# A change to a kernel

A Trainium2 kernel in Tile. Each change is traced through the code before it is run; then its result is given, and at the end why.

## The inputs

From the reference program:

~~~python
D_MODEL = 2048
BATCH = 1
SEQ = 1024
DEPTH = 1
DEC_BATCH = 8
DEC_SEQ = 1
PAST_LEN = 4096
PAGE_SIZE = 128
ATT_HEADS = 8
ATT_KV_HEADS = 2
ATT_HEAD_DIM = 128
ATT_WIDTH = ATT_HEADS * ATT_HEAD_DIM
ATT_KV_WIDTH = ATT_KV_HEADS * ATT_HEAD_DIM
ATT_SCALE = ATT_HEAD_DIM ** -0.5
IDX_HEADS = 16
IDX_DIM = 64
IDX_SCALE = (IDX_HEADS * IDX_DIM) ** -0.5
TOPK_MAX = 256
Q_BLOCK = 128
ML_HEADS = 4
ML_QK_DIM = 128
ML_V_DIM = 256
ML_WIDTH = ML_HEADS * ML_V_DIM
ML_CHUNK = 64
MIX_WIDTH = ATT_WIDTH + ML_WIDTH
RMS_EPS = 1e-6
IN_SIZES = (ATT_WIDTH, ATT_KV_WIDTH, ATT_KV_WIDTH, IDX_HEADS * IDX_DIM, IDX_DIM, IDX_HEADS, ATT_WIDTH,
            ML_HEADS * ML_QK_DIM, ML_HEADS * ML_QK_DIM, ML_WIDTH, ML_HEADS, ML_HEADS, ML_WIDTH, ML_WIDTH)
IN_WIDTH = sum(IN_SIZES)
kernel_name = "hymba_dsa_mlstm_decoder_step"
_drawn_inputs = setup_inputs
def setup_inputs(seed: int = 0) -> dict:
    key = jax.random.key(seed)
    ks = jax.random.split(key, 20)
    n_pages = PAST_LEN // PAGE_SIZE
    used = DEC_BATCH * n_pages
    n_pool = used + max(1, used // 4)
    f32 = jnp.float32
    page_table = jax.random.permutation(ks[0], n_pool)[:used].reshape(DEC_BATCH, n_pages).astype(jnp.int32)
    return {
        'x_prompt': jax.random.normal(ks[1], (BATCH, SEQ, D_MODEL), f32),
        'x_sample': jax.random.normal(ks[2], (DEC_BATCH, DEC_SEQ, D_MODEL), f32),
        'cache_k': jax.random.normal(ks[3], (DEPTH, n_pool, PAGE_SIZE, ATT_KV_HEADS, ATT_HEAD_DIM), f32),
        'cache_v': jax.random.normal(ks[4], (DEPTH, n_pool, PAGE_SIZE, ATT_KV_HEADS, ATT_HEAD_DIM), f32),
        'cache_idx_k': jax.random.normal(ks[5], (DEPTH, n_pool, PAGE_SIZE, IDX_DIM), f32),
        'state_C': 0.1 * jax.random.normal(ks[6], (DEPTH, DEC_BATCH, ML_HEADS, ML_V_DIM, ML_QK_DIM), f32),
        'state_n': 0.5 * jax.random.normal(ks[7], (DEPTH, DEC_BATCH, ML_HEADS, ML_QK_DIM), f32),
        'state_m': jax.random.normal(ks[8], (DEPTH, DEC_BATCH, ML_HEADS), f32),
        'page_table': page_table,
        'norm_w': 1.0 + 0.01 * jax.random.normal(ks[9], (DEPTH, D_MODEL), f32),
        'w_in': jax.random.normal(ks[10], (DEPTH, D_MODEL, IN_WIDTH), f32) * D_MODEL ** -0.5,
        'b_igate': 0.1 * jax.random.normal(ks[11], (DEPTH, ML_HEADS), f32),
        'b_fgate': 3.0 + 0.1 * jax.random.normal(ks[12], (DEPTH, ML_HEADS), f32),
        'ml_norm_w': 1.0 + 0.01 * jax.random.normal(ks[13], (DEPTH, ML_WIDTH), f32),
        'w_out': jax.random.normal(ks[14], (DEPTH, MIX_WIDTH, D_MODEL), f32) * MIX_WIDTH ** -0.5,
        'final_norm_w': 1.0 + 0.01 * jax.random.normal(ks[15], (D_MODEL,), f32),
    }
def setup_inputs(seed=0):
    import zlib
    import numpy as np
    out = dict(_drawn_inputs(seed))
    spreads = {}
    factors = {'norm_w': 3.364,
     'ml_norm_w': 200.0,
     'final_norm_w': 161.337,
     'b_igate': 2.965,
     'cache_k': 3.484,
     'cache_v': 3.563,
     'cache_idx_k': 3.615}
    for name, (base, spread) in spreads.items():
        noise = np.random.default_rng([zlib.crc32(name.encode()), seed]).standard_normal(out[name].shape)
        drawn = base * np.exp(spread * noise) if base else spread * noise
        out[name] = __import__('jax').numpy.asarray(drawn.astype(out[name].dtype))
    for name, factor in factors.items():
        out[name] = (out[name] * factor).astype(out[name].dtype)
    return out
~~~

## The kernel

This version passes the check below. Parts that the changes do not touch are left out, as marked.

~~~python
from contextlib import ExitStack
import numpy as np
import concourse.bass as bass
import concourse.tile as tile
from concourse import bacc, mybir
F32 = mybir.dt.float32
F32R = mybir.dt.float32r
BF16 = mybir.dt.bfloat16
I32 = mybir.dt.int32
AF = mybir.ActivationFunctionType
OP = mybir.AluOpType
AX = mybir.AxisListType
PSUM = bass.MemoryType.PSUM
D = 2048
S = 1024
NB = 8
# ... lines 17 to 36 left out
T_MV = 9
T_AK = 17
T_AV = 19
T_AQ = 21
T_MQ = 29
T_MK = 33
T_G = 37
T_AZ = 53
NT = 61
T_PRE = 58
# ... lines 47 to 81 left out
class Job:
    def __init__(self, name, start, end, weight, gen, *conds):
        self.name, self.start, self.end, self.weight, self.gen, self.conds = name, start, end, weight, gen, conds
class Lane:
# ... lines 86 to 89 left out
        self.done = set()
# ... lines 91 to 108 left out
    def step(self, now, amount=1.0):
        self.now = now
        self.debt -= amount
        while self.debt < 0:
            if self.cur is None and not self._ready():
                self.debt = 0.0
                return
            self.debt += self._next()
    def ensure(self, name):
        while name not in self.done:
            assert self.cur is not None or self.jobs, name
            self._next()
def body(tc, A, stop=None):
    nc = tc.nc
    V, SC, G, PE, SY = nc.vector, nc.scalar, nc.gpsimd, nc.tensor, nc.sync
    ctx = ExitStack()
    fix = ctx.enter_context(tc.tile_pool(name="fix", bufs=1))
    psj = ctx.enter_context(tc.tile_pool(name="psj", bufs=1, space=PSUM))
    psg = ctx.enter_context(tc.tile_pool(name="psg", bufs=5, space=PSUM))
    wst = ctx.enter_context(tc.tile_pool(name="wst", bufs=3))
# ... lines 129 to 135 left out
    def spin(n):
        p = psg.tile([128, 512], F32, name="bank")
        for _ in range(n):
            PE.matmul(p[:, :256], cmask[:, :128], cmask, start=True, stop=True)
    onesf = fix.tile([128, 128], F32, name="onesf")
    V.memset(onesf, 1.0)
    early = ExitStack()
    ear = early.enter_context(tc.tile_pool(name="ear", bufs=1, side="right"))
# ... lines 144 to 148 left out
    idxs = ear.tile([128, NB, 2], I32, name="idxs")
# ... lines 150 to 154 left out
    dec = fix.tile([128, T_G, NB], F32, name="dec")
    rstd = fix.tile([128, R], F32, name="rstd")
    pin = tc.keep_in_program_order
# ... lines 158 to 175 left out
    def wload(src, cols, pool, raws, bufs, tag=""):
# ... lines 177 to 179 left out
        def load(s, queue=SY):
            return queue.dma_start(raw[:, s, :cols], src[:, s])
# ... lines 182 to 185 left out
    def wsplit(src, cols, pool, raws, bufs, tie=False, tag=""):
        H, L, load, cast = wload(src, cols, pool, raws, bufs, tag)
# ... lines 188 to 192 left out
    evctx = ExitStack()
    evp = evctx.enter_context(tc.tile_pool(name="evp", bufs=6))
    xctx = ExitStack()
    xp = xctx.enter_context(tc.tile_pool(name="xp", bufs=1))
    xH = [xp.tile([128, R], F32R, name=f"xH{k}") for k in range(KT)]
    xL = [xp.tile([128, R], F32R, name=f"xL{k}") for k in range(KT)]
    def row_rstd(accs, out, n, r, tie=False):
        m = (n + 127) // 128
        p = bank()
        for c in range(m):
            w = min(128, n - c * 128)
            for x, acc in enumerate(accs):
                m1 = PE.matmul(p[:w, c:c + 1], acc[:, c * 128:c * 128 + w], onesf[:, 0:1],
# ... lines 206 to 214 left out
        G.tensor_tensor(r[:, :m], r[:, :m], mhalf.to_broadcast([128, m]), OP.pow)
        yield
        for c4 in range(0, m, 4):
            p = bank()
            n4 = min(512, n - c4 * 128)
            for c in range(c4, min(m, c4 + 4)):
                w = min(128, n - c * 128)
                m1 = PE.transpose(p[:, (c - c4) * 128:(c - c4) * 128 + w], r[:w, c:c + 1].to_broadcast([w, 128]),
# ... lines 223 to 227 left out
    x0ctx = ExitStack()
    x0 = x0ctx.enter_context(tc.tile_pool(name="x0", bufs=3))
# ... lines 230 to 234 left out
    def xbegin():
# ... lines 236 to 241 left out
        for _, _, load, _ in ws:
# ... lines 243 to 246 left out
        for _, _, load, _ in ws:
# ... lines 248 to 279 left out
    def chunks(t):
        return CHQ if T_IQ <= t < T_MV else CH
    def load_norms(t):
        j = t - T_AZ
        out = []
        for c0, cn in CH:
            cp = min(cn, S - c0)
            rb = evp.tile([128, CN], F32, name="ev")
            SY.dma_start(rb[:, :cp], rcS[j // 4][j % 4, c0:c0 + cp].partition_broadcast(128))
            out.append(rb)
        return out
    def evac(t, ps, cols, pool=None, norms=None):
# ... lines 292 to 294 left out
        for c, (c0, cn) in enumerate(chs):
            if full is not None:
                e = full[:cols, c0:c0 + cn]
            elif t < T_MV:
# ... lines 299 to 301 left out
            if T_MK <= t < T_G:
# ... lines 303 to 306 left out
            if t < T_G and c + 1 == len(chs):
                G.tensor_copy(dec[:cols, t, :], e[:, cp:cn])
            if t == T_MISC:
                pass
            elif t < T_MV:
# ... lines 312 to 316 left out
                for z in range(2):
                    for x, hl in enumerate((H, L)):
# ... lines 319 to 327 left out
            elif t < T_AQ:
# ... lines 329 to 331 left out
            elif t < T_MQ:
                j = t - T_AQ
                SY.dma_start(aqS[j // 4][(j % 4) * 128:(j % 4 + 1) * 128, c0:c0 + cp], e[:, :cp])
            elif t < T_G:
                j = t - T_MQ
# ... lines 337 to 349 left out
            elif t < T_AZ and (t - T_G) % 2 == 0:
                j = 8 + (t - T_G) // 2
# ... lines 352 to 354 left out
            elif t < T_AZ:
                j = 8 + (t - T_G) // 2
# ... lines 357 to 361 left out
                G.tensor_tensor(e, sg, e, OP.mult)
                G.tensor_tensor(s2, s2, e, OP.mult)
                SY.dma_start(gateS[j * 128:(j + 1) * 128, c0:c0 + cn], s2)
            else:
                late.append((c0, cn, cp, e))
        for c, (c0, cn, cp, e) in enumerate(late):
# ... lines 368 to 374 left out
            G.tensor_tensor(e, e, rb, OP.mult)
# ... lines 376 to 387 left out
    def index_weights(ev):
        for b4 in range(2):
            p = bank().rearrange("p (a b) -> p a b", a=4)
            for j in range(4):
                c0 = (b4 * 4 + j) * 128
                PE.transpose(p[:, j, :NMISC], ev[:NMISC, c0:c0 + 128], ident[:NMISC, :NMISC])
# ... lines 394 to 397 left out
    def job_index(groups):
        with tc.tile_pool(name="ix", bufs=2) as px:
# ... lines 400 to 415 left out
            for blocks in groups:
                n = len(blocks)
                Sv = []
                for i in blocks:
                    W = (i + 1) * 128
                    s = px.tile([128, S], F32, name="s")
                    Sv.append(s)
                    for h in range(16):
                        qi = qis[nq]
                        for c0, cn in cuts(W):
                            p = bank()
                            for x in range(2):
                                PE.matmul(p[:, :cn], qi[:, h % 4, :], ki[x][:, c0:c0 + cn], start=(x == 0), stop=(x == 1))
# ... lines 429 to 456 left out
                for q, i in enumerate(blocks):
# ... lines 458 to 462 left out
                for q, i in enumerate(blocks):
# ... lines 464 to 467 left out
                    tops.append(px.tile([128, S], BF16, name="qi", bufs=2))
# ... lines 469 to 471 left out
                for bit in range(30, -1, -1):
                    pin(V.tensor_scalar(cand, Tt, 1 << bit, None, OP.bitwise_or))
                    W0, W1 = ((i + 1) * 128 for i in blocks)
                    src = tops if bit >= 16 else Sv
                    V.tensor_scalar(junk2[:, :W1], src[1][:, :W1], cand[:, 1:2].bitcast(F32), None, OP.is_ge)
                    SC.activation(junk2[:, :W1], junk2[:, :W1], AF.Copy, accum_out=cnt[:, 1:2])
                    if bit >= 16:
                        V.tensor_scalar(junk[:, :W0], src[0][:, :W0], cand[:, 0:1].bitcast(F32), None, OP.is_ge)
                        SC.activation(junk[:, :W0], junk[:, :W0], AF.Copy, accum_out=cnt[:, 0:1])
                    else:
                        V.tensor_scalar(junk[:, :W0], src[0][:, :W0], cand[:, 0:1].bitcast(F32), None,
# ... lines 483 to 486 left out
                del tops, src
# ... lines 488 to 490 left out
                for q, i in enumerate(blocks):
# ... lines 492 to 506 left out
    def job_att():
        vctx.close()
        early.close()
        blocks = [(0, i) for i in range(7, -1, -1)] + [(1, i) for i in range(8)]
        pairs = [(g, i, hp) for g, i in blocks for hp in range(2)]
        with tc.tile_pool(name="at", bufs=2) as pa:
# ... lines 513 to 520 left out
            def load_v(g):
                vt = []
                for x in range(2):
                    vt.append(pa.tile([128, 512], F32, name="pP", bufs=6))
                    SY.dma_start(vt[x], avS[g][:, x * 512:x * 512 + 512])
                return vt
            def split_v(vt):
                vH, vL = (pa.tile([128, 8, 128], F32R, name=f"v{x}", bufs=1) for x in "HL")
                for b4 in range(2):
                    p = bank().rearrange("p (a b) -> p a b", a=4)
                    for j in range(4):
                        PE.transpose(p[:, j, :], vt[b4][:, j * 128:j * 128 + 128], ident)
# ... lines 533 to 552 left out
            def scores(pair, x, S2):
# ... lines 554 to 560 left out
                for hh in range(2):
# ... lines 562 to 564 left out
                    for z, (a_, b_) in enumerate(((qH, kH), (qH, kL), (qL, kH))):
                        PE.matmul(p[:, :cn], a_[:, h, :], b_[:, c0:c0 + cn], start=(z == 0), stop=(z == 2))
# ... lines 567 to 569 left out
                    S2["P"][hh].append(P)
            def soft(pair, S2):
                g, i, hp = pair
                cs = cuts((i + 1) * 128)
                for hh in range(2):
# ... lines 575 to 578 left out
                    for x, (c0, cn) in enumerate(cs):
# ... lines 580 to 584 left out
            def start():
                return {"st": [pa.tile([128, 6], F32, name="st", bufs=4) for _ in range(2)], "P": [[], []]}
            def groups(pair):
# ... lines 588 to 590 left out
                n0 = sum((k2 + kn) * 128 <= cs[0][1] for k2, kn in gs)
                return gs[:n0], gs[n0:]
            def values(pair, S2, gs):
# ... lines 594 to 597 left out
                for k2, kn in gs:
                    pt = bank()
                    for kk in range(kn):
                        c0 = (k2 + kk) * 128
                        x = int(c0 >= cs[0][1])
                        for hh in range(2):
                            PE.transpose(pt[:, kk * 256 + hh * 128:kk * 256 + hh * 128 + 128],
# ... lines 605 to 609 left out
                    for kk in range(kn):
                        ks_ = slice(kk * 256, kk * 256 + 256)
                        for z, (a_, b_) in enumerate(((vH, pH), (vH, pL), (vL, pH))):
                            PE.matmul(oT[:, :256], a_[:, k2 + kk, :], b_[:, ks_],
                                      start=(k2 + kk == 0 and z == 0), stop=(k2 + kk == i and z == 2))
            cost = [1.0 + (i + 1) * 0.5 for _, i, _ in pairs]
# ... lines 616 to 622 stand in the diff
            now = start()
            scores(pairs[0], 0, now)
            scores(pairs[0], 1, now)
            soft(pairs[0], now)
            yield 2
            for n, pair in enumerate(pairs):
# ... lines 629 to 655 left out
                if nxt is None or nxt[0] != g:
                    p = bank()
                    PE.transpose(p[:32, :128], cur["rc"].rearrange("p h i -> p (h i)"), ident)
# ... lines 659 to 668 left out
    def job_gates():
        gT = fix.tile([128, 3, 32], F32, name="gT")
        mlc["gT"] = gT
        with tc.tile_pool(name="gt", bufs=1) as pg:
# ... lines 673 to 699 left out
            for x in range(2):
                PE.transpose(pe[:1, x * 32:x * 32 + 32], e2[:, x:x + 1], ident[:32, :32])
# ... lines 702 to 711 left out
            PE.transpose(pc[:32, 0:1], mm[:, 0].rearrange("p h c -> p (h c)"), ident[:1, :1])
# ... lines 713 to 726 left out
            for x, src in enumerate((g, t2, b)):
                PE.transpose(p[:, x, :32], src, ident[:32, :32])
            V.tensor_copy(gT, p[:, 0:3, :32])
            yield 500
    def job_ml():
        gT = mlc["gT"]
        with tc.tile_pool(name="ml", bufs=2) as pm:
# ... lines 734 to 745 left out
            def load(c, h0):
# ... lines 747 to 750 left out
                SY.dma_start(rb.rearrange("p x h t -> p (x h t)"),
                             rowS[c, h0 // 2].rearrange("x h t -> (x h t)").partition_broadcast(128))
# ... lines 753 to 765 left out
            def prep(c, h0, qk, vT, dk, d, qt):
                pS = bank().rearrange("p (a b) -> p a b", a=4)
                for hh in range(2):
                    PE.matmul(pS[:, hh, :], qk[:, 2 + hh, :], qk[:, hh, :], start=True, stop=True)
                for hh in range(2):
                    PE.transpose(pS[:, 2 + hh, :], qk[:, 2 + hh, :], ident)
                if c < NT0 // 128:
                    pv = vT.rearrange("p (h x) t -> p h (x t)", h=2)
                else:
                    pv = bank().rearrange("p (a b) -> p a b", a=2)
                    for x in range(4):
                        PE.transpose(pv[:, x // 2, (x % 2) * 128:(x % 2) * 128 + 128], vT[:, x, :], ident)
# ... lines 778 to 785 left out
                G.tensor_copy(aH[:, :, 256:258], onec)
                G.tensor_scalar(aL[:, :, 256:258], onec, 0.0, None, OP.mult)
                return c, h0, dk, qt, ((dH, aH), (dH, aL), (dL, aH)), ((kH, aH), (kH, aL), (kL, aH))
            def main(c, h0, dk, qt, dv, kv):
                nds = []
                for hh in range(2):
                    h = h0 + hh
                    nd = bank()[:, :258]
                    if c:
                        PE.matmul(nd, qt[:, hh, :], C[:, h, :], start=True, stop=False)
                    for z, (l, r) in enumerate(dv):
                        PE.matmul(nd, l[:, hh, :], r[:, hh, :], start=(c == 0 and z == 0), stop=(z == 2))
                    nds.append(nd)
                    cu = bank()[:, :258]
                    for z, (l, r) in enumerate(kv):
                        PE.matmul(cu, l[:, hh, :], r[:, hh, :], start=(z == 0), stop=(z == 2))
# ... lines 802 to 816 left out
                G.tensor_scalar(st[:, 3], st[:, 2], 1.0 / 256, EPS, OP.mult, OP.add)
                G.tensor_tensor(st[:, 4], st[:, 3], mhalf.to_broadcast([128, 2]), OP.pow)
                G.tensor_tensor(st[:, 5], st[:, 4], st[:, 1], OP.mult)
                hms = []
                for hh in range(2):
                    hms.append(pm.tile([128, 256], F32, name="hm"))
                    V.tensor_scalar(hms[hh], nds[hh][:, :256], st[:, 5, hh:hh + 1], None, OP.mult)
                return c, h0, hms
            def tail(c, h0, hms):
                tsl = slice(c * 128, (c + 1) * 128)
                pH = bank().rearrange("p (a b) -> p a b", a=4)
                for hh in range(2):
                    for x in range(2):
                        PE.transpose(pH[:, hh * 2 + x, :], hms[hh][:, x * 128:x * 128 + 128], ident)
# ... lines 831 to 835 left out
            for _ in range(5):
# ... lines 837 to 840 left out
            ld.append(load(*steps[2]))
# ... lines 842 to 844 left out
            for n in range(len(steps)):
# ... lines 846 to 848 left out
                if n + 3 < len(steps):
                    ld.append(load(*steps[n + 3]))
# ... lines 851 to 853 left out
                    if n + 2 < len(steps):
                        dcs = [decay(*ld.pop(0))]
                    yield 1
            tail(*mid)
# ... lines 858 to 874 stand in the diff
            iqs = pd.tile([64, 16, NB], F32, name="iqs", bufs=1)
            g8 = pd.tile([128, 8], F32, name="g8", bufs=1)
            SY.dma_start(g8, A["cst"][:, C_G8:C_G8 + 8])
# ... lines 878 to 884 left out
            SY.dma_start(wib, miscS[64:80, S:R].partition_broadcast(128))
# ... lines 886 to 890 left out
            def fetch(m):
                if m < NB * 4:
                    kp = pd.tile([128, 4, 128], F32, name="kp", bufs=3)
                    pin(G.indirect_dma_start(out=kp.rearrange("p r k -> p (r k)"), out_offset=None, in_=A["cik"],
                                             in_offset=bass.IndirectOffsetOnAxis(ap=idx[:, m:m + 1], axis=0)))
                    kps.append(kp)
# ... lines 897 to 900 left out
            for b in range(NB):
                ps = bank()
                for c in range(4):
# ... lines 904 to 911 left out
                    for r in range(4):
                        PE.matmul(ps[:, c * 128:c * 128 + 128], kp[:, r, :], bd[:, r].rearrange("p g h -> p (g h)"),
# ... lines 914 to 919 left out
            for b in range(NB):
                PE.matmul(pn[0:1, b * 16:b * 16 + 16], dec[0:64, T_MISC, b:b + 1], iqs[:, :, b], start=True, stop=True)
# ... lines 922 to 926 left out
    def job_dsel():
        NP1 = NPG + 1
        with tc.tile_pool(name="dq", bufs=1, side="right") as pd:
            sp = pd.tile([128, NB, NP1], F32, name="sp")
            pti = pd.tile([128, NB * NPG], I32, name="pti")
            SY.dma_start(pti, A["pt"].partition_broadcast(128))
# ... lines 933 to 941 left out
            def total(src):
                with nc.allow_low_precision("counts"):
                    V.tensor_reduce(cb, src, AX.X, OP.add)
                p = bank()
                PE.matmul(p[:, :NB], onesb, cb, start=True, stop=True)
# ... lines 947 to 971 left out
            def ranks(m):
                mf = m.rearrange("p b g -> p (b g)")
                p1 = bank()
                PE.matmul(p1[:, :NB * NP1], trib, mf, start=True, stop=True)
                p2 = bank()
                PE.matmul(p2[:, :NB * NP1], onesb, mf, start=True, stop=True)
# ... lines 978 to 999 left out
            pti2 = pd.tile([128, 2, 256], I32, name="ri")
            ptf = pd.tile([128, 2, 256], BF16, name="ptf")
            V.tensor_scalar(pti2[:, 0], pti[:, 0:256], 4, None, OP.arith_shift_right)
# ... lines 1003 to 1008 stand in the diff
                for u in range(2):
                    ug = slice(u * 16, u * 16 + 16)
                    oa = pd.tile([128, 16, 16], BF16, name="oa", bufs=1)
# ... lines 1012 to 1019 left out
                                        ptf[:, x, c0:c0 + 16].unsqueeze(2).to_broadcast([128, 16, 16]), OP.mult)
                    V.tensor_scalar(ob[:, :, 0], ob[:, :, 0], cst[:, C_PIX:C_PIX + 1], None, OP.mult)
                    for g in range(16):
                        PE.matmul(ph[:16, b * 48:(b + 1) * 48], oa[:, g, :], ob[:, g].rearrange("p a b -> p (a b)"),
                                  start=(u == 0 and g == 0), stop=(u == 1 and g == 15))
                    yield 2800
            pv = ph[:16, :NB * 48].rearrange("p (b x l) -> p b x l", b=NB, x=3)
            ra = pd.tile([16, NB, 16], F32, name="ra")
            rb = pd.tile([16, NB, 16], F32, name="rb")
            V.tensor_copy(rb, pv[:, :, 2, :])
            V.scalar_tensor_tensor(ra, pv[:, :, 1, :], 16.0, rb, OP.mult, OP.add)
            V.tensor_copy(rb, pv[:, :, 0, :])
            V.scalar_tensor_tensor(ra, ra, 128.0, rb, OP.mult, OP.add)
# ... lines 1033 to 1035 left out
            SY.dma_start(idxs, slotS.rearrange("b (u p) -> p b u", p=128), allow_slow_non_contiguous=True)
            yield 2000
    def job_dml():
        with tc.tile_pool(name="dm", bufs=1, side="right") as pd:
            gi = pd.tile([128, 2, 4, NB], F32, name="gi")
            SY.dma_start(gi[:, 0], miscS[80:84, S:R].partition_broadcast(128))
            SY.dma_start(gi[:, 1], miscS[84:88, S:R].partition_broadcast(128))
            bb = pd.tile([128, 2, 4], F32, name="bb")
            SY.dma_start(bb, A["bg"].partition_broadcast(128))
# ... lines 1045 to 1047 left out
            SY.dma_start(m0, A["sm"].partition_broadcast(128))
            for _ in range(4):
                yield 2000
            pin(V.tensor_tensor(gi, gi, bb.unsqueeze(3).to_broadcast([128, 2, 4, NB]), OP.add))
            ig, lf = gi[:, 0], gi[:, 1]
# ... lines 1053 to 1066 left out
            mq = dec[:, T_MQ:T_MQ + 4, :]
            mk = dec[:, T_MK:T_MK + 4, :]
# ... lines 1069 to 1073 left out
            for _ in range(3):
                yield 2000
            pn = bank()
            PE.matmul(pn[:, :32], onesf, qn.rearrange("p h b -> p (h b)"), start=True, stop=True)
# ... lines 1078 to 1082 left out
            with tc.tile_pool(name="dv", bufs=1, side="right") as pr:
                rows(pr, lambda j: kw[:, j] if j < 4 else mq[:, j - 4], krowS)
            yield 6000
            ho = pd.tile([128, 4, 2, NB], F32, name="ho")
            with tc.tile_pool(name="dc", bufs=2, side="right") as pc:
                def fetch(b, u):
                    bc = pc.tile([128, 2, 2, 128], F32, name="bc")
                    for x in range(2):
                        SY.dma_start(bc[:, x].rearrange("p a b -> p (a b)"),
                                     krowS[b, x * 512 + u * 256:x * 512 + u * 256 + 256].partition_broadcast(128))
# ... lines 1093 to 1096 left out
                for b in range(NB):
                    for u in range(2):
# ... lines 1099 to 1101 left out
                        for y in range(2):
                            h = u * 2 + y
                            pin(SC.activation(Cb[:, y], Cb[:, y], AF.Copy, scale=aa[:, h, b:b + 1]))
                            for x in range(2):
                                V.scalar_tensor_tensor(Cb[:, y, x], bc[:, 0, y], dec[:, T_MV + h * 2 + x, b:b + 1],
# ... lines 1107 to 1117 left out
            pq = bank()
            PE.matmul(pq[:, :64], onesf, h2.rearrange("p a b c -> p (a b c)"), start=True, stop=True)
            qv = pq[:, :64].rearrange("p (h x b) -> p h x b", h=4, x=2)
            V.tensor_copy(t1, qv[:, :, 0])
            V.tensor_tensor(t1, qv[:, :, 1], t1, OP.add)
            V.tensor_scalar(t1, t1, 1.0 / 256, EPS, OP.mult, OP.add)
            G.tensor_tensor(t1, t1, mhalf.unsqueeze(2).to_broadcast([128, 4, NB]), OP.pow)
# ... lines 1125 to 1130 stand in the diff
            c64 = pd.tile([64, 2, 64], F32, name="c64")
            cc = pd.tile([64, 2], F32, name="cc")
            for x in range(2):
                V.tensor_tensor(c64[:, x].rearrange("p (b h) -> p b h", h=8),
                                cntp[0:64, x].unsqueeze(2).to_broadcast([64, NB, 8]),
                                ident[0:64, 0:64].rearrange("p (b h) -> p b h", h=8), OP.mult)
            V.tensor_reduce(cc, c64, AX.X, OP.add)
            bias = pd.tile([64, 256], F32, name="bias")
            SY.dma_start(bias, A["cst"][:64, C_I256:C_I256 + 256])
# ... lines 1140 to 1172 stand in the diff
                    v = V.tensor_tensor(jk.rearrange("p (v h) d -> p v h d", v=2),
                                    kg[u].rearrange("p (v d) -> p v d", v=2).unsqueeze(2).to_broadcast([128, 2, 4, 128]),
                                    qb.rearrange("p (v h) d -> p v h d", v=2), OP.mult)
                    pin(v)
                    V.tensor_reduce(lT[:, u, b * 8:b * 8 + 8], jk, AX.X, OP.add)
                V.tensor_tensor(kn[:, b, :].rearrange("p (v h) -> p v h", v=2),
# ... lines 1179 to 1185 stand in the diff
            pn = bank()
            PE.matmul(pn[:64, 0:1], kn.rearrange("p b h -> p (b h)"), onesf[:, 0:1], start=True, stop=True)
            st = pd.tile([64, 8], F32, name="st")
            P = pd.tile([64, 256], F32, name="P")
# ... lines 1190 to 1202 left out
            p3 = bank()
            for u in range(2):
                PE.transpose(p3[:, u * 64:u * 64 + 64], P[:, u * 128:u * 128 + 128], ident[:64, :64])
            PE.matmul(p3[:, 128:192], pb, ident[:64, :64], start=True, stop=True)
# ... lines 1207 to 1223 stand in the diff
                                PT[:, 2, b * 8:b * 8 + 8].rearrange("p (v h) -> p v h", v=2),
                                dec[:, T_AV:T_AV + 2, b].unsqueeze(2).to_broadcast([128, 2, 4]), OP.mult)
            V.tensor_tensor(ot, po[:, :64].rearrange("p (b h) -> p h b", b=NB), kn.rearrange("p b h -> p h b"), OP.add)
# ... lines 1227 to 1232 stand in the diff
        return "att" in lanes[0].done
    def ix_free():
        return "index" in lanes[0].done
    def ix_weight(blocks):
        w = [(i + 1) * 128 for i in blocks]
        return (sum(16 * (x * 1.53 + 100) + 7.0 * x for x in w) + 6000 + 15 * (w[0] * 0.3 + w[1] * 0.3 + 900)
                + 16 * (w[0] * 1.3 + w[1] * 0.95 + 850))
# ... lines 1240 to 1251 stand in the diff
    pb0 = None
    def mixload(ci, k, pool, tie=False):
        c0, cn = CB[ci]
        h = pool.tile([128, cn], F32R, name=f"mH{k}", bufs=1)
# ... lines 1256 to 1259 left out
        src = attS[k // 4][(k % 4) * 128:(k % 4 + 1) * 128] if k < 8 else hS[(k - 8) * 128:(k - 7) * 128]
        SY.dma_start(h.bitcast(F32), src[:, c0:c0 + cn])
# ... lines 1262 to 1275 left out
    def wsrc(t, q):
        return A["wm"][q] if t == 0 else A["wa"][t - 1 if t < T_MV else t - 9, q]
    def mm(ps, cols, t, q, c, H, L, between={}):
        c0, cn = chunks(t)[c]
        for k in range(4):
# ... lines 1281 to 1284 left out
            for w_, x_, z in ((H, xH, 0), (H, xL, 1), (L, xH, 2)):
                m = PE.matmul(ps[:cols, :cn], w_[:, k, :cols], x_[kk][:, c0:c0 + cn],
# ... lines 1287 to 1289 left out
    def proj(ts, hook=None):
        pss = []
        for x, t in enumerate(ts):
            nc_ = len(chunks(t))
            if x:
                pss.append([bank() for c in range(nc_)])
            else:
                pss.append([psj.tile([128, 512], F32, name=f"pj{(t * nc_ + c) % 3}") for c in range(nc_)])
        for q in range(4):
            ws = []
            for x, t in enumerate(ts):
                cols = NMISC if t == 0 else 128
                with tc.high_priority():
# ... lines 1303 to 1306 left out
                    elif x:
                        ws.append(wsplit(wsrc(t, q), cols, x0, 2, 4, True))
                    else:
                        ws.append(wsplit(wsrc(t, q), cols, wst, 2, 3))
# ... lines 1311 to 1316 stand in the diff
                for c in range(len(pss[x])):
# ... lines 1318 to 1325 stand in the diff
            for k in pend[:2]:
                mids.append(mixload(0, pend.pop(0), pb0, True))
        return pss
    vctx = ExitStack()
    def vproj():
        pv = vctx.enter_context(tc.tile_pool(name="pv", bufs=1))
        c0, cn = CB[0]
        now = 4.0 * T_MV
        parts = (((0, 1, 2), (0,)), ((3, 4), (1, 2, 3)))
        spans = [len(bs) * 512 + len(js) * cn for bs, js in parts]
        for g in range(2):
            for (bs, js), span in zip(parts, spans):
                ps = [bank() if x is None else psj.tile([128, 512], F32, name=f"pj{x}")
                      for x in (None, 0, 1, 2, None)[:len(bs) + len(js)]]
                for n in range(KT):
# ... lines 1341 to 1347 left out
                    for p, b in zip(ps, bs):
                        for z, (w_, x_) in enumerate(prods):
                            PE.matmul(p, x_[:, b * 128:b * 128 + 128], w_.rearrange("p a b -> p (a b)"),
                                      start=(n == 0 and z == 0), stop=(n == KT - 1 and z == 2))
                    for p, j in zip(ps[len(bs):], js):
                        for z, (w_, x_) in enumerate(prods):
                            PE.matmul(p[:, :cn], w_[:, j, :], x_[:, c0:R],
                                      start=(n == 0 and z == 0), stop=(n == KT - 1 and z == 2))
                    amount = 16.0 * span / (sum(spans) * KT)
                    for lane in lanes:
                        lane.step(now, amount)
                    now += amount
                with tc.high_priority():
# ... lines 1361 to 1366 left out
                    for p, j in zip(ps[len(bs):], js):
                        for t0, t1 in ((c0, c0 + 256), (c0 + 256, R)):
                            e = evp.tile([128, CN], F32, name="ev")
                            V.tensor_tensor(e[:, :t1 - t0], p[:, t0 - c0:t1 - c0], rstd[:, t0:t1], OP.mult)
                            if t1 == R:
                                G.tensor_copy(dec[:, T_MV + g * 4 + j, :], e[:, S - t0:R - t0])
# ... lines 1373 to 1377 left out
    def xhook(q, ws):
        if q:
            ws.append(wsplit(wsrc(0, q), NMISC, wst, 2, 3, True))
# ... lines 1381 to 1392 left out
    pss = proj((0, 1, 2), xhook)
    with tc.high_priority():
        for _ in norm:
            pass
    x0ctx.close()
    with tc.tile_pool(name="mp", bufs=1) as mp, tc.tile_pool(name="iqp", bufs=1) as iqp:
        with tc.high_priority():
            misc = evac(0, pss[0], NMISC, mp)
        with tc.high_priority():
            for t in (1, 2):
                evac(t, pss[t], 128, iqp)
        for t in range(3, T_MV):
            pss = proj((t,))
            with tc.high_priority():
                evac(t, pss[0], 128, iqp)
# ... lines 1408 to 1410 left out
    for t in range(T_AK, NT):
        if t == T_AZ:
            lanes[0].ensure("att")
        norms = load_norms(t) if t >= T_AZ else None
        pss = proj((t,))
        if t == T_PRE:
            lanes[0].ensure("ml")
            lanes[1].ensure("dml")
            pb0 = mctx.enter_context(tc.tile_pool(name="pb0", bufs=1, side="right"))
        with tc.high_priority():
            evac(t, pss[0], 128, None, norms)
        if t == T_PRE:
# ... lines 1423 to 1425 left out
    xctx.close()
    evctx.close()
    korder = PRE + tuple(k for k in range(KT) if k not in PRE)
    tm = ctx.enter_context(tc.tile_pool(name="tm", bufs=1))
    yctx = ExitStack()
    pb = yctx.enter_context(tc.tile_pool(name="pb", bufs=2))
    pm = mctx.enter_context(tc.tile_pool(name="pm", bufs=2, side="right"))
    def finish(ys, accs):
# ... lines 1434 to 1438 left out
        for _ in rr:
# ... lines 1440 to 1450 left out
    for t in range(KT):
        p = bank()[:, :cn]
        n = 0
        for q in range(4):
# ... lines 1455 to 1457 left out
            for k in range(4):
                mH, mL = mixb[0][korder[q * 4 + k]]
                for w_, x_ in ((H, mH), (H, mL), (L, mH)):
                    PE.matmul(p, w_[:, k, :], x_, start=(n == 0), stop=(n == 47))
# ... lines 1462 to 1466 left out
        ys.append(y)
        sq = pb.tile([128, cn], F32, name="sq")
        SC.activation(sq if t else acc, y, AF.Square)
        if 0 < t < KT - 1:
            G.tensor_tensor(acc, acc, sq, OP.add)
        if mids:
            mixmake(*mids.pop(0), True, pb)
        if 1 <= t <= len(PRE):
            mids.append(mixload(1, korder[t - 1], tm, True))
    todo = finish(ys, (acc, sq))
    mctx.close()
    NBK = NT0 // 128
    pt = ctx.enter_context(tc.tile_pool(name="pt", bufs=1, side="right"))
    ss = pt.tile([128, NBK, 8], F32, name="ss")
    yt = [[None] * 4 for _ in range(NBK)]
    def wslice(g, n):
        return A["wt"][g, n].rearrange("p (a b) -> p a b", a=4)
    def resid(g):
# ... lines 1485 to 1488 left out
        SY.dma_start(f, A["fnr"][g * 512:g * 512 + 512].partition_broadcast(128))
        return f
    def block(p, b, n, H, L):
        mH, mL = mixb[1][korder[n]]
        bs = slice(b * 128, b * 128 + 128)
        for x_, w_, z in ((mH, H, 0), (mL, H, 1), (mH, L, 2)):
            PE.matmul(p, x_[:, bs], w_.rearrange("p a b -> p (a b)"), start=(n == 0 and z == 0),
                      stop=(n == KT - 1 and z == 2))
    def close(g, b, p, f):
        y = yt[b][g]
        V.tensor_tensor(y, p, y, OP.add)
        jk = pt.tile([128, 512], BF16, name="jk")
        SC.activation(jk, y, AF.Square, accum_out=ss[:, b, g:g + 1])
        if g < 3:
            G.tensor_tensor(y, y, f, OP.mult)
        if g == 2:
            V.tensor_tensor(ss[:, b, 4:5], ss[:, b, 0:1], ss[:, b, 1:2], OP.add)
            V.tensor_tensor(ss[:, b, 4:5], ss[:, b, 4:5], ss[:, b, 2:3], OP.add)
            V.tensor_scalar(ss[:, b, 4:5], ss[:, b, 4:5], 1.0 / D, EPS, OP.mult, OP.add)
        if g == 3:
            V.tensor_scalar(ss[:, b, 5:6], ss[:, b, 3:4], 1.0 / D, ss[:, b, 4:5], OP.mult, OP.add)
            G.tensor_tensor(ss[:, b, 6:7], ss[:, b, 5:6], mhalf, OP.pow)
            rs = ss[:, b, 6:7]
            SC.activation(yt[b][0], yt[b][0], AF.Copy, scale=rs)
            SY.dma_start(A["yP"][b, :, 0:512], yt[b][0])
            V.scalar_tensor_tensor(y, y, rs, f, OP.mult, OP.mult)
            SY.dma_start(A["yP"][b, :, 1536:2048], y)
            SC.activation(yt[b][1], yt[b][1], AF.Copy, scale=rs)
            SC.dma_start(A["yP"][b, :, 512:1024], yt[b][1])
            V.tensor_scalar(yt[b][2], yt[b][2], rs, None, OP.mult)
            SY.dma_start(A["yP"][b, :, 1024:1536], yt[b][2])
    homes = ((0, 1, 2, None, None), (None, 0, 1, None, None), (2, None, None, 0, 1), (None,) * 5)
    pw = None
    for g in range(4):
        ps = [bank() if x is None else psj.tile([128, 512], F32, name=f"pj{x}") for x in homes[g]]
        ws = []
        for n in range(KT):
# ... lines 1526 to 1532 left out
            ws.append((H, L))
            for b in range(NBK if g < 3 else 2):
                block(ps[b], b, n, H, L)
            if not g:
                if n < 4:
                    mids.append(mixload(1, korder[len(PRE) + n], pt, True))
# ... lines 1539 to 1542 left out
        if not g:
            for _ in todo:
                pass
            yctx.close()
            pw = ctx.enter_context(tc.tile_pool(name="pw", bufs=1))
        for b in range(NBK):
            if g == 3 and b > 1:
                for n, (H, L) in enumerate(ws):
                    block(ps[b], b, n, H, L)
            with tc.high_priority():
                close(g, b, ps[b], f)
    ctx.close()
def layout(x_prompt, x_sample, cache_k, cache_v, cache_idx_k, state_C, state_n, state_m, page_table,
# ... lines 1556 to 1565 left out
    korder = PRE + tuple(k for k in range(KT) if k not in PRE)
# ... lines 1567 to 1576 left out
    a["ck"] = npa(cache_k)[0].reshape(POOL * 128, 256)
    a["cv"] = npa(cache_v)[0].reshape(POOL * 128, 256)
# ... lines 1579 to 1583 left out
    a["pte"] = np.repeat(pt.reshape(32, 8).T, 16, axis=0)
# ... lines 1585 to 1603 left out
    A = {}
    for name, a in arrays.items():
        A[name] = nc.dram_tensor(f"in_{name}_dram", a.shape, mybir.dt.from_np(a.dtype), kind="ExternalInput").ap()
    for name, shape in OUTS.items():
        A[name] = nc.dram_tensor(f"out_{name}_dram", shape, F32, kind="ExternalOutput").ap()
# ... lines 1609 to 1617 left out
~~~

## The check

Each version is built for the chip and then run in the instruction-level simulator with its race detector on. The run must end, and the outputs must be finite and agree with the reference within bounds. A version can fail by a data race, a semaphore race, a deadlock, NaN or inf, wrong values, a read of memory that it has not written, or a refusal by the build. The simulator fills memory that was never written with NaN and refuses most reads of bytes that still belong to an earlier tile. Tile gives a tile its slot at its first write; tiles of one tag take their slots in the order in which the code first writes them, while other ready work may be reordered; a deadlock over slots is found when the kernel is built.

## Change 1, to the kernel above

~~~diff
--- before.py
+++ after.py
@@ -616,7 +616,7 @@
             load_k(0)
             vt = load_v(0)
             pre = load_q(*blocks[0])
-            yield 4
+            yield 8
             split_v(vt)
             split_q(*pre)
             pre = load_q(*blocks[1])
@@ -858,17 +858,18 @@
             for h in range(4):
                 SY.dma_start(A["C_p"][h], C[:, h, :256])
                 SY.dma_start(A["n_p"][h].rearrange("(p o) -> p o", o=1), C[:, h, 256:257])
+    fine = set()
     slotS = tc.dram_tile([NB, 256], I32, name="slotS")
     krowS = dt_([NB, 1024], "krowS")
     qrowS = dt_([NB, 1024], "qrowS")
     def rows(pool, col, dst):
-        vr = pool.tile([NB, 8, 128], F32, name="vr")
         for x in range(2):
+            vr = pool.tile([NB, 4, 128], F32, name="vr")
             p = bank().rearrange("p (a b) -> p a b", a=4)
             for y in range(4):
                 PE.transpose(p[:NB, y, :], col(x * 4 + y), ident)
-            V.tensor_copy(vr[:, x * 4:x * 4 + 4], p[:NB])
-        SY.dma_start(dst, vr.rearrange("p a b -> p (a b)"))
+            V.tensor_copy(vr, p[:NB])
+            SY.dma_start(dst[:, x * 512:x * 512 + 512], vr.rearrange("p a b -> p (a b)"))
     def job_dscore():
         with tc.tile_pool(name="ds", bufs=2, side="right") as pd:
             iqr = pd.tile([128, 4, 16, NB], F32, name="iqr", bufs=1)
@@ -1003,6 +1004,9 @@
             V.tensor_scalar(pti2[:, 1], pti[:, 0:256], 15, None, OP.bitwise_and)
             V.tensor_copy(ptf, pti2)
             yield 5000
+            with tc.tile_pool(name="dr", bufs=1, side="right") as pq:
+                rows(pq, lambda j: dec[:, T_AQ + j, :], qrowS)
+            yield 1000
             i16 = cst[:, C_I16:C_I16 + 16].unsqueeze(1).to_broadcast([128, 16, 16])
             ph = bank()
             for b in range(NB):
@@ -1125,6 +1129,27 @@
             V.tensor_tensor(hh, hh, t1.unsqueeze(2).to_broadcast([128, 4, 2, NB]), OP.mult)
             SY.dma_start(hS[:, S:R].rearrange("(a p) b -> p a b", p=128), hh.rearrange("p h x b -> p (h x) b"))
             yield 3000
+    dctx = ExitStack()
+    first = []
+    def gather(src, b, pool, bufs):
+        out = []
+        for u in range(2):
+            g = pool.tile([128, 256], F32, name="kv", bufs=bufs)
+            gi = G.indirect_dma_start(out=g, out_offset=None, in_=A[src],
+                                      in_offset=bass.IndirectOffsetOnAxis(ap=idxs[:, b, u:u + 1], axis=0))
+            out.append(g)
+            if not u:
+                pin(gi)
+        return out
+    def qload(b, pool, bufs):
+        qb = pool.tile([128, 8, 128], F32, name="qb", bufs=bufs)
+        SY.dma_start(qb.rearrange("p a b -> p (a b)"), qrowS[b].partition_broadcast(128))
+        return qb
+    def job_dfirst():
+        dp = dctx.enter_context(tc.tile_pool(name="dp", bufs=1, side="right"))
+        for b in range(2):
+            first.append((qload(b, dp, 2), gather("ck", b, dp, 4)))
+        yield 1
     def job_datt():
         with tc.tile_pool(name="da", bufs=1, side="right") as pd:
             kn = pd.tile([128, NB, 8], F32, name="kn")
@@ -1140,33 +1165,17 @@
             bn = pd.tile([64, 1], F32, name="bn")
             V.tensor_scalar(bn, cc[:, 1:2], -1.0, POS, OP.add, OP.mult)
             lT = pd.tile([128, 2, 64], F32, name="lT")
-            def gather(src, b):
-                out = []
-                for u in range(2):
-                    g = pd.tile([128, 256], F32, name="kv", bufs=6)
-                    gi = G.indirect_dma_start(out=g, out_offset=None, in_=A[src],
-                                         in_offset=bass.IndirectOffsetOnAxis(ap=idxs[:, b, u:u + 1], axis=0))
-                    out.append(g)
-                    if not u:
-                        pin(gi)
-                return out
-            def qload(b):
-                qb = pd.tile([128, 8, 128], F32, name="qb", bufs=3)
-                SY.dma_start(qb.rearrange("p a b -> p (a b)"), qrowS[b].partition_broadcast(128))
-                return qb
-            kgs = [gather("ck", b) for b in range(2)]
-            with tc.tile_pool(name="dq", bufs=1, side="right") as pq:
-                rows(pq, lambda j: dec[:, T_AQ + j, :], qrowS)
-            qbs = [qload(b) for b in range(2)]
-            yield 2500
-            yield 2500
+            kgs = [k for _, k in first]
+            qbs = [q for q, _ in first]
+            vgs = []
             yield 2500
             V.tensor_scalar(bias, bias, cc[:, 0:1], NEG, OP.is_ge, OP.mult)
             for b in range(NB):
                 if b + 2 < NB:
-                    kgs.append(gather("ck", b + 2))
-                if b + 2 < NB:
-                    qbs.append(qload(b + 2))
+                    kgs.append(gather("ck", b + 2, pd, 10))
+                    qbs.append(qload(b + 2, pd, 3))
+                else:
+                    vgs.append(gather("cv", b + 2 - NB, pd, 10))
                 qb, kg = qbs.pop(0), kgs.pop(0)
                 for u in range(2):
                     jk = pd.tile([128, 8, 128], F32, name="jk", bufs=1)
@@ -1179,7 +1188,7 @@
                                 dec[:, T_AQ:T_AQ + 8, b].rearrange("p (v h) -> p v h", v=2),
                                 dec[:, T_AK:T_AK + 2, b].unsqueeze(2).to_broadcast([128, 2, 4]), OP.mult)
                 yield 5000
-            vgs = [gather("cv", b) for b in range(2)]
+            vgs += [gather("cv", b, pd, 10) for b in range(2, 4)]
             p2 = bank()
             for u in range(2):
                 PE.transpose(p2[:64, u * 128:u * 128 + 128], lT[:, u, :], ident)
@@ -1207,17 +1216,21 @@
             PT = pd.tile([128, 3, 64], F32, name="PT")
             V.tensor_copy(PT, p3[:, :192].rearrange("p (a b) -> p a b", a=3))
             yield 4000
+            fine.add(1)
             po = bank()
             for b in range(NB):
-                if b + 2 < NB:
-                    vgs.append(gather("cv", b + 2))
+                if b + 4 < NB:
+                    vgs.append(gather("cv", b + 4, pd, 10))
                 vg = vgs.pop(0)
                 for v in range(2):
                     o = b * 8 + v * 4
                     for u in range(2):
-                        PE.matmul(po[:, o:o + 4], vg[u][:, v * 128:v * 128 + 128], PT[:, u, o:o + 4],
-                                  start=(u == 0), stop=(u == 1))
-                yield 2500
+                        m = PE.matmul(po[:, o:o + 4], vg[u][:, v * 128:v * 128 + 128], PT[:, u, o:o + 4],
+                                      start=(u == 0), stop=(u == 1))
+                        if not v and not u:
+                            pin(m)
+                yield 3000
+            fine.discard(1)
             ot = pd.tile([128, 8, NB], F32, name="ot")
             for b in range(NB):
                 V.tensor_tensor(kn[:, b, :].rearrange("p (v h) -> p v h", v=2),
@@ -1227,6 +1240,7 @@
             for x in range(2):
                 SY.dma_start(attS[x][:, S:R].rearrange("(a p) b -> p a b", p=128), ot[:, x * 4:x * 4 + 4])
             yield 3000
+        dctx.close()
     def att_free():
         return "datt" in lanes[1].done
     def dml_free():
@@ -1240,12 +1254,13 @@
     groups = ((2, 3), (4, 5), (6, 7))
     lanes = [Lane([Job("gates", T_MV, T_MV + 1.5, 8500, job_gates),
                    Job("index", T_MV, 35.5, 3000 + sum(map(ix_weight, groups)), lambda: job_index(groups)),
-                   Job("att", T_MQ, 47.75, 2 * 2 * sum(2 * (1 + (i + 1) * 0.5) for i in range(8)) + 6, job_att, att_free),
+                   Job("att", T_MQ, 47.75, 2 * 2 * sum(2 * (1 + (i + 1) * 0.5) for i in range(8)) + 10, job_att, att_free),
                    Job("ml", T_G + 11.25, T_PRE, 38, job_ml)]),
              Lane([Job("dscore", T_MV, 18, 16 + 128 + 2, job_dscore),
-                   Job("dsel", T_MV, 34, 2000 + 31 * 1700 + 10000 + 16 * 2800 + 2000, job_dsel),
-                   Job("datt", T_MQ, 38.5, 7500 + 8 * 5000 + 4000 + 8 * 2500 + 3000, job_datt, ix_free),
-                   Job("dml", T_G + 11.25, T_PRE - 0.5, 20000 + 16 * 2500 + 5000, job_dml, dml_free)])]
+                   Job("dsel", T_MV, 34, 2000 + 31 * 1700 + 11000 + 16 * 2800 + 2000, job_dsel),
+                   Job("dfirst", T_MK, 34.5, 1, job_dfirst),
+                   Job("datt", T_MQ, 38.5, 2500 + 8 * 5000 + 4000 + 8 * 3000 + 3000, job_datt, ix_free),
+                   Job("dml", T_G + 11, T_PRE - 0.5, 20000 + 16 * 2500 + 5000, job_dml, dml_free)])]
     gateV = gateS.rearrange("(k p) r -> k p r", p=128)
     mixb = [[None] * KT for _ in CB]
     mctx = ExitStack()
@@ -1311,6 +1326,7 @@
             if hook:
                 with tc.high_priority():
                     xloads(q)
+            done = set()
             for x, t in enumerate(ts):
                 cols = NMISC if t == 0 else 128
                 H, L = ws[x]
@@ -1318,8 +1334,12 @@
                     step = lambda: next(norm, None)
                     between = {(2, 0): {0: step}, (2, 1): {0: step, 2: step}}.get((x, c)) if hook and q == 3 else None
                     mm(pss[x][c], cols, t, q, c, H, L, between or {})
-            for lane in lanes:
-                lane.step(ts[0] * 4 + q)
+                    for y in tuple(fine):
+                        done.add(y)
+                        lanes[y].step(ts[0] * 4 + q, 1.0 / len(pss[x]))
+            for y, lane in enumerate(lanes):
+                if y not in fine and y not in done:
+                    lane.step(ts[0] * 4 + q)
             if len(mids) > 3 or mids and not pend:
                 for _ in range(2):
                     mixmake(*mids.pop(0), True)
~~~

### Trace

1. The diff, in order.
- `job_att`: `yield 4` becomes `yield 8`; no memory.
- `fine = set()` is new. `rows` now uses a `vr` of `[NB, 4, 128]` per half, with two DMAs into column halves of `dst`.
- `job_dsel`: pool `dr` on the right side, `rows(pq, lambda j: dec[:, T_AQ + j, :], qrowS)` and `yield 1000`, all before `ph = bank()`.
- `dctx`, `first` and `job_dfirst` are new, and `gather` and `qload` move out of `job_datt`: pool `dp` holds 2 `qb` and 4 `kv` tiles.
- `job_datt`: the first two pages come from `first`; tag `kv` goes from 6 to 10 bufs; `cv` gathers start earlier; the old `rows` call and two `yield 2500` go.
- Output loop: `fine.add(1)`, look-ahead 4, one pinned matmul per b, `yield 3000`; `dctx.close()` follows the `da` pool.
- Job table: weights, new `dfirst`, `dml` start 48 instead of 48.25.
- `proj`: lanes listed in `fine` step once per chunk.

2. `rows`. For x=0 four transposes fill `p[:NB, 0..3, :]`, `V.tensor_copy(vr, p[:NB])` writes 8×512 fp32, and a DMA sends it to columns 0..511. For x=1 columns 512..1023 follow. Does the second copy overwrite `vr` under the first DMA? With `bufs=1` the second tile takes its slot at its first write, after the first DMA releases it. One bank holds 4×128 fp32, which is 2 KiB. The two halves cover 1024 columns, so `krowS` and `qrowS` are complete. Closed by the slot rule.

3. Stack of right-side pools. `ear` opens first and holds `idxs`. `dq` closes when `dsel` ends; `dfirst` then opens `dp`, and `datt` opens `da` over it. Closing runs `da`, `dctx.close()`, then `early.close()` in `job_att`, which `att_free` holds until `"datt" in lanes[1].done`. `dr` opens and closes inside `dq` with no yield between. Does `dp` outlive its readers? `kgs` and `qbs` for b=0,1 are consumed in the score loop, before the close. The order is last in, first out.

4. Slots of `kv` in `da`. Ten slots make five pairs. Pairs in write order: k2..k7 (0..5), v0,v1 (6,7) at b=6,7, v2,v3 (8,9), then v4 (10) at output b=0, v5 (11) at b=1, v7 (13) at b=3. v0 takes k3's slots after the b=3 products. v4 takes k7's slots, read at b=7. v5 takes v0's slots; v0's matmuls are issued at b=0, before b=1's gather. v7 takes v2's, read at b=2. Every reused pair has its last reader earlier in program order. `qb` in `da`: q2..q7 on three slots, q5 over q2 at b=3 after q2 was read at b=2. No cycle.

5. `po` accumulation. Each four-column group has `start=(u == 0), stop=(u == 1)`, adjacent for u=0,1. The Trainium skill's PSUM page says a start clears the bits over the bank and quadrants but not the data, and no earlier group in `po` adds again. `proj` chunk steps insert these matmuls after `mm` for a chunk has ended its q part; `pss` banks are other tiles. The pin on u=0 keeps the printed order. Safe.

6. `fine`. When `datt` adds 1 in an ordinary step, the next tile steps lane 1 by `1.0 / len(pss[x])` per chunk and records it in `done`. When `fine.discard(1)` happens mid-tile, `done` still prevents a second full step in that q. The iteration is over `tuple(fine)`, so mutation is harmless. Only pacing changes.

7. Space. In `datt` `dp` adds 2×4 KiB + 4×1 KiB = 12 KiB, and `kv` adds 4 KiB. During the overlap with `ix`, `dp` stands where `dq` had stood. The totals of the other pools lie in omitted lines, so no sum can be formed.

8. Who writes the bytes that the moved `rows` reads? `T_AQ + j` for j=0..7 is 21..28. The writer is `G.tensor_copy(dec[:cols, t, :], e[:, cp:cn])` in `evac(t, ...)`, called after `proj((t,))` returns. Slice 28 therefore exists only after all four q steps of t=28. Previously the read stood in `datt`, whose start `T_MQ` = 29 comes after that.

9. When does `dsel` reach the call? Its start is `T_MV` = 9, with no condition, so no printed gate waits for tile 28. It follows `dscore`, whose end is 18, and its own end is 34. Its weight is 2000 + 52700 + 11000 + 44800 + 2000 = 112500. After the call remain `yield 1000`, 16×2800 = 44800 and 2000, together 47800, or 42.5%. The work before is 64700, or 57.5%.

10. The pace by hand. `_next` and `_ready` are left out, but `Job` holds `start`, `end` and `weight`, and the lane receives `now` in quarter tiles. Spreading the weight from 18 to 34 puts the call at 18 + 0.575×16 = 27.2, during t=27. First trips of the bit search fall near 18.3; the 31 trips end near 25.8; the two 5000 yields carry it to 27.2; the last page trip falls near 33.7. At 27.2 `dec[:, 27]` and `dec[:, 28]` have no writer yet in program order.

11. Could the call come later than tile 28? It would need 29 or more. If `dscore` ended late at 22 while 34 held, the call would be at 34 − 0.425×12 = 28.9, still early. A pace spread over 9 to 34 from a start at 18 would give 32.4, but would end `dsel` at 43, past the ends of 34.5 and 38.5 given to `dfirst` and `datt`. The printed ends favour the early call. The omitted lane code leaves some doubt.

12. Consequence. Tile orders a read against earlier writes; a later `G.tensor_copy` becomes a write after the read. The transposes for j=6,7 then take bytes of `dec` that were never written. `dec` is the only tile of its name in pool `fix`, which opens first and stays open to the end, so no previous tile owns these bytes and the simulator holds NaN there. The transposes put NaN values into `p`, which `V.tensor_copy(vr, p[:NB])` reads. Nothing in the printed path replaces them.

13. Weighing. Slots, pool order, PSUM groups and stepping close. The one open fault is the moved `rows` call, ungated against tile 28 and paced to about tile 27. It depends on the build-time pace rather than on a schedule. The forecast is NaN entering through the unwritten query columns, with a plain report of an unwritten read as the neighbouring label, and a pass if the omitted lane code delays the call.

Verdict before the run: it produces NaN or inf (chance of passing: 36 in 100).

### Result

The version produced NaN or inf.

~~~text
NonfiniteError: bank_7085 has 2048 nan elements, 50%
~~~

## Trying a fix

Steps 8, 10 and 12 found it. `bank_7085` read as `p[:NB]` has 8×4×128 = 4096 elements; 2048 NaN are two transposes, `dec` slices 27 and 28. Moving `rows` into `job_dfirst`, start `T_MK` = 33, supplies both before `qload` and preserves the early fetch.

~~~diff
--- before.py
+++ after.py
@@ -1005,7 +1005,4 @@
             V.tensor_copy(ptf, pti2)
             yield 5000
-            with tc.tile_pool(name="dr", bufs=1, side="right") as pq:
-                rows(pq, lambda j: dec[:, T_AQ + j, :], qrowS)
-            yield 1000
             i16 = cst[:, C_I16:C_I16 + 16].unsqueeze(1).to_broadcast([128, 16, 16])
             ph = bank()
@@ -1147,4 +1144,7 @@
         return qb
     def job_dfirst():
+        with tc.tile_pool(name="dr", bufs=1, side="right") as pq:
+            rows(pq, lambda j: dec[:, T_AQ + j, :], qrowS)
+        yield 1
         dp = dctx.enter_context(tc.tile_pool(name="dp", bufs=1, side="right"))
         for b in range(2):
@@ -1258,6 +1258,6 @@
                    Job("ml", T_G + 11.25, T_PRE, 38, job_ml)]),
              Lane([Job("dscore", T_MV, 18, 16 + 128 + 2, job_dscore),
-                   Job("dsel", T_MV, 34, 2000 + 31 * 1700 + 11000 + 16 * 2800 + 2000, job_dsel),
-                   Job("dfirst", T_MK, 34.5, 1, job_dfirst),
+                   Job("dsel", T_MV, 34, 2000 + 31 * 1700 + 10000 + 16 * 2800 + 2000, job_dsel),
+                   Job("dfirst", T_MK, 34.5, 2, job_dfirst),
                    Job("datt", T_MQ, 38.5, 2500 + 8 * 5000 + 4000 + 8 * 3000 + 3000, job_datt, ix_free),
                    Job("dml", T_G + 11, T_PRE - 0.5, 20000 + 16 * 2500 + 5000, job_dml, dml_free)])]
~~~

At start 33 tiles 21 to 28 have been evacuated, so all eight transposes read written slices. `dr` needs 2 KiB and closes before `dp` opens, so it adds no height to the stack. The `qload` reads follow both stores into `qrowS`. Weights match the yields again. The remaining risk is that the left-out `_ready` treats a start differently, or that the early NaN hid a fault in the `kv` slots or the `fine` stepping; both look small. Chance of passing: 84 in 100.

The patched version passed the check.

The run confirms that the call in `job_dfirst` follows the writers of all eight slices; the patched version was not run on a chip. It cures the fault and keeps the first pages' early fetch, but gives up the call inside `dsel`. That `T_MK` holds the job back, and that the NaN slices were 27 and 28, rest on left-out lane code. After `ix_free` in `job_datt` is another place, but too late for the early `qload`.

## Why change 1 failed

Tile orders a read only after writes traced before it, and by the check's rule memory never written is NaN. Before the change the call stood in `job_datt`, whose start `T_MQ` = 29 and condition `ix_free` put it behind the writers; `dsel` has no such gate.

A chip would be harmed by the code's order: two heads would use bytes that are not their queries.

The trace in hindsight. Steps 8 to 10 decided it. The result settles step 11's doubt about a pass: half a bank fits slice 26 present and the next two missing. Slices 23 and 24 missing from the x = 0 half would give the same count, so it is the pace of step 10 that points to 27 and 28. Step 5 is false in "The pin on u=0 keeps the printed order": `if not v and not u` pins one of the four matmuls of each b, so v=1 has no pin at u=0. Step 6 is inexact in "the next tile": `fine` is read after every `mm` and `done` is made anew for each q, so the steps per chunk begin with the next q, which may lie in the same tile. Steps 9 to 11 rested on the left-out lane code and on a start at 18. In step 10 "the two 5000 yields" was inferred from the weight; one `yield 5000` is printed in that stretch. Step 7 could form no total; the patched version keeps `dp` and the ten `kv` slots, and its pass shows that the space suffices.

To carry over. When a read moves into a job paced against a producing loop, compare the job's place at that yield with the last tile that writes the bytes, since a start number that used to guard the read no longer applies.
